# A change to a kernel

A Trainium2 kernel in raw Bass. Each change is traced through the code before it is run; then its result is given, and at the end why.

## The inputs

From the reference program:

~~~python
D_MODEL = 1024
BATCH = 1
SEQ = 256
DEPTH = 2
N_MIXERS = 4
D_FF = 2816
EPS = 1e-6
S5_GROUP = 16
S5_GROUPS = D_MODEL // S5_GROUP
S5_STATE = 64
DT_MIN = 1e-3
DT_MAX = 1e-1
CONV_W = 31
GM_CHUNK = 128
GM_E = 2 * D_MODEL
GM_HEADS = 8
HEAD_DIM = 64
AT_HEADS = D_MODEL // HEAD_DIM
PATTERNS = ((128, 1), (512, 4), (2048, 16))
N_PATTERNS = len(PATTERNS)
BLOCK = 128
NUM_BUCKETS = 32
MAX_DISTANCE = 2048
N_A_LAYERS = DEPTH // 2
N_B_LAYERS = DEPTH - N_A_LAYERS
ALPHA = (2.0 * DEPTH) ** 0.25
BETA = (8.0 * DEPTH) ** -0.25
LN_EPS = 1e-5
NEG_INF = -1e30
RET_HEADS = 4
RET_QK_DIM = D_MODEL // RET_HEADS
RET_V_DIM = 2 * D_MODEL // RET_HEADS
RET_CHUNK = 128
RET_IN = 2 * RET_HEADS * RET_QK_DIM + 2 * RET_HEADS * RET_V_DIM
NSA_HEADS = 16
NSA_GROUPS = 4
NSA_REP = NSA_HEADS // NSA_GROUPS
NSA_HEAD_DIM = D_MODEL // NSA_HEADS
N_BRANCH = 3
CMP_STRIDE = 16
CMP_LEN = 2 * CMP_STRIDE
CMP_HIDDEN = 256
SLC_BLOCK = 64
SLC_TOPK = 16
WINDOW = 512
Q_BLOCK = 128
PEER_HEADS = 8
def setup_inputs(seed=0):
    out = dict(first_inputs(seed))
    for name, value in second_inputs(seed + 1).items():
        if name != "x":
            out[name + "_2"] = value
    return out
def setup_inputs(seed=0):
    import zlib
    import numpy as np
    out = dict(_drawn_inputs(seed))
    spreads = {}
    factors = {'s5_a_re': 200.0,
     's5_b_glu': 8.0,
     'cv_b_in': 6.198,
     'cv_dw_b': 3.854,
     'cv_ln_b': 6.541,
     'cv_b_out': 4.499,
     'ada_b_2': 3.247,
     'kv_ada_b_2': 29.218,
     'cmp_pe_2': 8.0,
     'cmp_b1_2': 64.0,
     's5_a_im': 15.884,
     's5_log_dt': 15.933,
     's5_b_re': 23.762,
     's5_b_im': 24.406,
     's5_c_re': 23.658,
     's5_c_im': 24.693}
    for name, (base, spread) in spreads.items():
        noise = np.random.default_rng([zlib.crc32(name.encode()), seed]).standard_normal(out[name].shape)
        drawn = base * np.exp(spread * noise) if base else spread * noise
        out[name] = jnp.asarray(drawn.astype(out[name].dtype))
    for name, factor in factors.items():
        out[name] = (out[name] * factor).astype(out[name].dtype)
    return out
~~~

## The kernel

This version passes the check below. Parts that the changes do not touch are left out, as marked.

~~~python
from contextlib import ExitStack, contextmanager, nullcontext
import numpy as np
import concourse.bass as bass
from concourse import mybir
ALU = mybir.AluOpType
ACT = mybir.ActivationFunctionType
AX = mybir.AxisListType
F32 = mybir.dt.float32
F32R = mybir.dt.float32r
U32 = mybir.dt.uint32
I32 = mybir.dt.int32
P = 128
D = 1024
KC = D // P
T = 256
TT = T // P
FF = 2816
TILE = 1024
# ... lines 19 to 27 left out
NG, NR, HD = 4, 4, 64
NH = NG * NR
CS, CL, CHID = 16, 32, 256
NCMP = T // CS - 1
PH, PK, PTOP = 8, 128, 16
# ... lines 33 to 44 left out
STATE, GH = 64, 16
# ... lines 46 to 66 left out
class Ring:
    def __init__(self, k, total):
# ... lines 69 to 73 left out
        self.early = k.nc.alloc_semaphore("early")
# ... lines 75 to 79 left out
    def part(self, n, half, lo):
        return self.k.parts[:, (2 * n + half) % HALVES, lo, :]
# ... lines 82 to 85 left out
    def wait_used(self, eng, n, more=0):
# ... lines 87 to 104 left out
    def stream(self, sp, early=(), late=()):
        for dst, src in early:
# ... lines 107 to 123 left out
        for dst, src in late:
# ... lines 125 to 152 left out
    k.cleared = list(sems.values())
class Steps:
    def __init__(self, eng, sem):
        self.eng, self.sem, self.n = eng, sem, 0
    def done(self, ins):
        ins.then_inc(self.sem, 1)
        self.n += 1
    def wait(self):
        self.eng.wait_ge(self.sem, self.n)
# ... lines 162 to 182 left out
def bc(ap, shape):
    return ap.broadcast_to(shape)
def rows_to_columns(k, src):
    with stage(k, "turned hi") as (s, block):
# ... lines 187 to 197 left out
        two = lambda ap: ap.rearrange("p (c t) -> p c t", c=2)
# ... lines 199 to 209 left out
def split_columns(k, src, n=KC):
# ... lines 211 to 226 left out
def part(k, lo, n, m):
    return k.hT[:, lo, :, :].rearrange("p c t -> p (c t)")[:, 0:n * m].rearrange("p (c t) -> p c t", c=n)
def products(pe, out, a, b, start, stop):
    for x, y in ((0, 0), (0, 1), (1, 0)):
        last = pe.matmul(out, a(x), b(y), start=start and x + y == 0, stop=stop and x == 1)
    return last
# ... lines 233 to 238 left out
        rows = out.rearrange("(a p) n -> p a n", p=P)
# ... lines 240 to 302 left out
        self.k, self.s, self.last = k, s, last
# ... lines 304 to 359 left out
class Entry:
# ... lines 361 to 364 left out
    bank = (0, 1, 2, 2, 3, 3, 7, 7)
# ... lines 366 to 440 left out
    def enter(self, s, block, first, done):
# ... lines 442 to 450 left out
        bank = (0, 1, 2, 2, 3, 3, 7, 7)
# ... lines 452 to 480 left out
        def _(v):
# ... lines 482 to 484 left out
            def gain(tt, h):
                src = half(k.tmp[:, tt, :], h) if self.bias else k.ps[:, 2 * tt + h, :]
# ... lines 487 to 533 left out
class ModEntry:
# ... lines 535 to 538 left out
    def leave(self, s, block, last, stored=None):
# ... lines 540 to 603 left out
    def enter(self, s, block, first, done):
# ... lines 605 to 648 left out
        def _(v):
# ... lines 650 to 657 left out
            elif ln:
# ... lines 659 to 661 left out
                def moments(tt):
# ... lines 663 to 666 left out
                    st.wait()
# ... lines 668 to 679 left out
                v.tensor_scalar(k.x[:, 1, :], k.x[:, 1, :], aggr(1)[:, 0:1], inv(1), ALU.subtract, ALU.mult).then_inc(s["e_normed"], 1)
# ... lines 681 to 694 left out
            for kc in range(KC):
# ... lines 696 to 700 left out
                v.tensor_tensor(k.hT[:, 1, kc, :], self.value(kc), k.hT[:, 0, kc, :].bitcast(F32), ALU.subtract).then_inc(s["e_lo"], 1)
# ... lines 702 to 721 left out
    def rows(self, v, s, f):
        k = self.k
        if self.ln and 2 <= f < 2 + 2 * TT:
            n, tt = (f - 2) // TT, (f - 2) % TT
            if n:
                v.wait_ge(s["e_rows"], tt + 1)
            v.tensor_tensor(k.x[:, tt, :], k.x[:, tt, :], ln_row(k, 1 + n), ALU.add if n else ALU.mult).then_inc(s["e_rows"], 1)
# ... lines 729 to 732 left out
class SplitEntry:
    sems = "e_sum e_func e_hi e_lo"
    def __init__(self, k, src, other=None):
        self.k, self.src, self.other, self.more = k, src, other, None
    def enter(self, s, block, first, done):
        k, src, other = self.k, self.src, self.other
        @block.scalar
        def _(act):
            def gelu(kc):
                act.wait_ge(s["e_sum"], kc + 1)
                act.activation(src[:, kc, :], src[:, kc, :], ACT.Gelu_apprx_tanh).then_inc(s["e_func"], 1)
# ... lines 744 to 747 left out
            for kc in range(KC):
# ... lines 749 to 752 left out
                act.activation(k.hT[:, 0, kc, :], src[:, kc, :], ACT.Copy).then_inc(s["e_hi"], 1)
# ... lines 754 to 756 left out
        def _(v):
            def add(kc):
                v.tensor_tensor(src[:, kc, :], src[:, kc, :], other[:, kc, :], ALU.add).then_inc(s["e_sum"], 1)
# ... lines 760 to 764 left out
            for kc in range(KC):
# ... lines 766 to 768 left out
                v.tensor_tensor(k.hT[:, 1, kc, :], src[:, kc, :], k.hT[:, 0, kc, :].bitcast(F32), ALU.subtract).then_inc(s["e_lo"], 1)
def warm(k, pe, tile, n):
    hi = k.w.part(tile, 0, 0)
    for j in range(n):
        pe.matmul(k.ps[:, 6 + j % 2, :], hi[:, 0:P], hi, start=True, stop=True)
def splitting(k, block, first, n, after=None, act_first=None, entry=None, ahead=0, beside=None, leave=None, root=True):
    done = k.w.split_before(first)
    done_hi = max(done, 2) if entry else done
    if isinstance(entry, SplitEntry):
        done = max(done, 1)
# ... lines 779 to 820 left out
        last = products(pe, out, lambda lo: k.w.part(n, half, lo)[:, q * P:(q + 1) * P],
                        lambda lo: k.hT[:, lo, kc, :], start=kc == 0, stop=kc == KC - 1)
# ... lines 823 to 835 left out
def paired_column_product(k, pe, n, out, i=0, columns=None):
    for half in range(2):
        k.w.wait_split(pe, n, half, i)
        for q in range(KC // 2):
            kc = half * (KC // 2) + q
            hi, lo = (k.w.part(n, half, p)[:, q * P:(q + 1) * P] for p in range(2))
# ... lines 842 to 853 left out
        for tt in range(TT):
# ... lines 855 to 857 left out
    for tt in range(TT):
# ... lines 859 to 870 left out
def project_columns(k, n, evacuate, early=(), entry=None, ahead=0, finish=None, root=True):
# ... lines 872 to 896 left out
        splitting(k, block, first, n, after, entry=entry, ahead=ahead, beside=beside, root=root)
# ... lines 898 to 928 left out
        splitting(k, block, first, n, after if evacuate else None, ahead=ahead, entry=entry,
                  beside=beside and (lambda v, f: beside(v, s["beside"], f)), leave=leave)
# ... lines 931 to 935 left out
        self.k, self.row, self.rows, self.n = k, first_row, rows, KC * rows
# ... lines 937 to 977 left out
class ModSums:
    def __init__(self, k, parts, kept, bank, norms, s):
        self.k, self.kept, self.bank, self.norms, self.s = k, kept, bank, norms, s
        self.rows = [(p.row + r, p.acc[r]) for p in parts for r in range(p.rows)]
# ... lines 982 to 999 left out
    def scalar(self, act, between=None):
        k = self.k
        for half in range(2):
            act.wait_ge(self.s["m_summed"], half + 1)
            act.activation(self.kept[:, half * HALF:(half + 1) * HALF], k.ps[0:MOD_ROWS, self.bank + half, :],
                           ACT.Copy).then_inc(self.s["m_out"], 1)
# ... lines 1006 to 1011 left out
        act.activation(k.mod_cols[:, KC * self.first:KC * (self.first + len(self.rows))].rearrange("p (n c) -> p n c", c=KC),
                       k.ps[:, self.bank, 0:KC * MOD_ROWS].rearrange("p (c n) -> p n c", c=KC)[:, 0:len(self.rows), :],
                       ACT.Copy).then_inc(self.s["m_columns"], 1)
# ... lines 1015 to 1033 left out
class HeldUps:
    def __init__(self, k, n, func, dst, bank, s):
        self.k, self.n, self.func, self.dst, self.bank, self.s = k, n, func, dst, bank, s
        self.first = k.w.take(n)
    def tensor(self, pe, last=False):
# ... lines 1039 to 1046 left out
    def store(self, act, f):
        self.k.w.wait_used(act, self.first + f)
        act.activation(self.dst[:, f, :], self.k.ps[:, self.bank + (f + 1) % 2, 0:T], self.func).then_inc(self.s["h_stored"], 1)
# ... lines 1050 to 1056 left out
def held_downs(k, items, src, s, block, lo_in_order, summed, ready, gelus, weights):
# ... lines 1058 to 1086 left out
    def _(pool):
        def item(f, j):
# ... lines 1089 to 1092 left out
            pool.tensor_tensor(k.gatedT[:, j % 2, 0, :], a, bc(k.iota[:, 0:1], [P, T]), ALU.subtract).then_inc(s["held_hi"], 1)
            pool.wait_ge(s["held_hi"], f + 1)
            pool.tensor_tensor(k.gatedT[:, j % 2, 1, :], a, k.gatedT[:, j % 2, 0, :].bitcast(F32),
                               ALU.subtract).then_inc(s["held"], 1)
        for f in range(items):
            item(f, f % 2)
def gated_mlp(k, items, ups, func, factor, early=(), start=True, beside=None, entry=None, ahead=0, late=(), paired=True, within=None, ready=None, leave=None):
    per = ups + 1
    deep = 4 // ups if paired else 4
    def bank(j, u):
# ... lines 1103 to 1109 left out
    done = k.w.split_before(first)
# ... lines 1111 to 1113 left out
    with (nullcontext(within) if within else stage(k, " ".join(names))) as (s, block):
# ... lines 1115 to 1177 left out
        def splits(eng, split, post, done, close=None):
# ... lines 1179 to 1183 left out
            def one(g, j, i):
                early = known(g) and g == 0
# ... lines 1186 to 1245 left out
        def _(pool):
            def item(f, j, i):
# ... lines 1248 to 1252 left out
                pool.tensor_tensor(k.gatedT[:, j % 2, 0, :], k.acted[:, j % 2, :], bc(k.iota[:, 0:1], [P, T]),
                                   ALU.subtract).then_inc(s["gated_hi"], 1)
                pool.wait_ge(s["gated_hi"], f + 1)
                pool.tensor_tensor(k.gatedT[:, j % 2, 1, :], k.acted[:, j % 2, :], k.gatedT[:, j % 2, 0, :].bitcast(F32),
                                   ALU.subtract).then_inc(s["gated"], 1)
# ... lines 1258 to 1262 left out
def ffn(k, i, j, entry, leave, early=(), beside=None, ahead=1, paired=True):
# ... lines 1264 to 1290 left out
class ScanTables:
# ... lines 1292 to 1308 left out
    def scalar(self, act, n, s):
# ... lines 1310 to 1318 left out
        if n == 3:
            act.wait_ge(s["bc_in"], 64)
            for h in range(2):
                ps, cs = slice(64 * h, 64 * h + 64), slice(GH * h, GH * h + GH)
# ... lines 1323 to 1332 left out
    def place(self, act, s, b, part):
# ... lines 1334 to 1337 left out
        for dst, at, h in self.places[b]:
            ps = slice(64 * h, 64 * h + 64)
            act.activation(dst[part][ps, :, at:at + GH], self.sums[b % 2][part][ps], ACT.Copy).then_inc(s["placed"], 1)
# ... lines 1341 to 1347 left out
    def work(self, v, s):
# ... lines 1349 to 1351 left out
        tt = lambda o, a, b, op: st.link(v.tensor_tensor(q(o), q(a), q(b), op))
# ... lines 1353 to 1389 left out
        def times_step(o, a):
# ... lines 1391 to 1393 left out
            st.wait()
# ... lines 1395 to 1402 left out
        def product(b, src, factor, before, negative):
# ... lines 1404 to 1409 left out
            st.wait()
# ... lines 1411 to 1414 left out
            st.wait()
# ... lines 1416 to 1423 left out
            st.wait()
# ... lines 1425 to 1441 left out
        for n in range(6):
            m = 1 << n
            lo, hi = slice(0, m), slice(m, 2 * m)
# ... lines 1445 to 1447 left out
            st.wait()
# ... lines 1449 to 1452 left out
            st.wait()
# ... lines 1454 to 1459 left out
            st.wait()
# ... lines 1461 to 1470 left out
def s5(k, entry, leave):
# ... lines 1472 to 1475 left out
    with stage(k, "stored g_turned g_act g_dve moved " + entry.sems) as (s, block):
# ... lines 1477 to 1482 left out
        def _(pe):
# ... lines 1484 to 1487 left out
            for n, (part, g) in enumerate(batches):
# ... lines 1489 to 1492 left out
                last.then_inc(s["g_turned"], 1)
            warm(k, pe, first, 18)
        def put(n):
            part, g = batches[n]
            return into[part][:, 4 * g:4 * g + 4, :].rearrange("p s m -> p (s m)"), k.ps[:, n % 4, :]
        def after(act, f):
            k.w.wait_used(act, first + f)
            act.activation(at.u[:, f, :], k.ps[:, 4 + f % 4, 0:T], ACT.Copy).then_inc(s["stored"], 1)
        splitting(k, block, first, KC, after, entry=entry)
# ... lines 1502 to 1505 left out
        def _(act):
            act.wait_ge(s["stored"], KC)
            for n in range(0, 16, 2):
                act.wait_ge(s["g_turned"], n + 1)
                act.activation(*put(n), ACT.Copy).then_inc(s["g_act"], 1)
                act.activation(*moves(KC - 2)[n], ACT.Copy)
        @block.vector
        def _(v):
            v.wait_ge(s["stored"], KC)
            for n in range(1, 16, 2):
                v.wait_ge(s["g_turned"], n + 1)
# ... lines 1517 to 1538 left out
    with stage(k, "v_ready v_read dve mult_ready zed by_sin s_real s_ready m_ready m_zeroed m_stored y_ready y_read") as (s, block):
# ... lines 1540 to 1543 left out
        def _(pe):
# ... lines 1545 to 1592 left out
            hi = k.w.part(ahead, 0, 0)
            for j in range(14):
                pe.matmul(k.ps[:, j % 2, :], hi[:, 0:P], hi, start=True, stop=True)
        two = lambda ap: ap.rearrange("p (n t) -> p n t", n=2)
        @block.vector
        def _(v):
# ... lines 1599 to 1601 left out
            def by_cos(g):
# ... lines 1603 to 1607 left out
                v.tensor_tensor(two(at.work[g % 3]), two(k.ps[:, g % 4, :]), angle(at.cos, g), ALU.mult).then_inc(s["v_read"], 1)
            by_cos(0)
            for g in range(groups):
# ... lines 1611 to 1613 left out
                v.tensor_tensor(two(z), two(k.ps[:, g % 4, :]), angle(at.sin, g), ALU.mult).then_inc(s["v_read"], 1)
# ... lines 1615 to 1617 left out
                st.wait()
# ... lines 1619 to 1625 left out
                st.wait()
                st.link(v.tensor_tensor(two(a), two(z), angle(at.cos, g), ALU.mult))
                v.tensor_tensor(two(z), two(z), angle(at.sin, g), ALU.mult).then_inc(s["by_sin"], 1)
# ... lines 1629 to 1636 left out
        def _(pool):
            mult = at.mult.rearrange("p (s q) -> p s q", q=NQ)
            def turn(g):
                if g:
                    pool.wait_ge(s["zed"], g)
                pool.tensor_copy(mult[:, :, 1:NQ], bc(at.mag4[:, 4 * g:4 * g + 4].unsqueeze(2), [P, 4, NQ - 1])).then_inc(s["mult_ready"], 1)
# ... lines 1643 to 1656 left out
            def states(g):
                a, z = at.work[g % 3], at.z[g % 2]
                pool.wait_ge(s["by_sin"], g + 1)
                pool.tensor_tensor(a[:, 0:T], a[:, 0:T], z[:, T:2 * T], ALU.subtract).then_inc(s["s_real"], 1)
# ... lines 1661 to 1705 left out
def conv(k, mods, entry, leave):
# ... lines 1707 to 1726 left out
    done = k.w.split_before(first)
    names = "stored zero_v zero_p gated_v gated_p tap_v product tap_p diagonal tap_t chunk_v chunk_p chunk_t mean_in centred squared_ var_in rooted inverse normed "
    with stage(k, names + Entry.sems + " " + MOD_SEMS) as (s, block):
# ... lines 1730 to 1838 left out
        def _(v):
# ... lines 1840 to 1865 left out
            for c in range(KC):
                if c == 0:
                    v.wait_ge(s["mean_in"], 1)
                v.tensor_tensor(z[:, c, :], z[:, c, :], mean, ALU.subtract).then_inc(s["centred"], 1)
# ... lines 1870 to 1933 left out
def retention_core(k, mods, qk, val, gate, dec, leave):
# ... lines 1935 to 1940 left out
    done = k.w.split_before(first)
# ... lines 1942 to 1947 left out
    bank = lambda h, tt: 4 + 2 * (h % 2) + tt
# ... lines 1949 to 1952 left out
    with stage(k, names + LEAVE_SEMS) as (s, block):
# ... lines 1954 to 1959 left out
        def _(pe):
            def score(h):
                for c in range(2):
                    pe.matmul(k.ps[:, h, 0:T], qk[:, 8 + 2 * h + c, 0:P], qk[:, 2 * h + c, :], start=c == 0, stop=c == 1)
                for c in range(2):
                    last = pe.matmul(k.ps[:, h, T:T + P], qk[:, 8 + 2 * h + c, P:T], qk[:, 2 * h + c, P:T],
                                     start=c == 0, stop=c == 1)
                last.then_inc(s["scored"], 1)
# ... lines 1968 to 1976 left out
            def turn(h):
                pe.wait_ge(s["scaled"], 2 * h + 2)
# ... lines 1979 to 2013 left out
                                       (s["lo"], kc + 1)) for kc in (n_tiles - 2, n_tiles - 1)],
                              lambda tt, half: k.ps[:, 2 * tt + half, :], s)
        @block.scalar
        def _(act):
            def scale(h):
# ... lines 2019 to 2021 left out
                for tt in range(TT):
                    act.wait_ge(s["centred"], 2 * h + tt + 1)
                    act.activation(columns(h, tt), columns(h, tt), ACT.Copy,
                                   scale=inverse(h)[:, tt:tt + 1]).then_inc(s["scaled"], 1)
            def columns_hi(h):
                act.wait_ge(s["turned"], h + 1)
                for kc in range(4 * h, 4 * h + 4):
                    if kc >= KC:
                        k.w.wait_used(act, first + kc - KC)
                    act.activation(k.hT[:, 0, kc % KC, :], turned(kc), ACT.Copy).then_inc(s["hi"], 1)
# ... lines 2032 to 2057 left out
        def _(v):
            st = Steps(v, s["dve"])
            for h in range(RH):
                v.wait_ge(s["scored"], h + 1)
                v.tensor_tensor(prob[:, h, :], k.ps[:, h, 0:384], dec[:, h, :], ALU.mult).then_inc(s["decayed"], 1)
            def moments(h):
# ... lines 2064 to 2066 left out
                st.wait()
# ... lines 2068 to 2072 left out
                st.wait()
                v.wait_ge(s["moments"], h + 1)
                for tt in range(TT):
                    v.scalar_tensor_tensor(columns(h, tt), k.ps[:, bank(h, tt), :], aggr(h, tt)[:, 0:1],
                                           gate[:, tt, 512 * h:512 * h + 512], ALU.subtract, ALU.mult).then_inc(s["centred"], 1)
# ... lines 2078 to 2080 left out
            def columns_lo(h):
                for kc in range(4 * h, 4 * h + 4):
                    v.wait_ge(s["hi"], 2 * (kc // 2) + 2)
                    v.tensor_tensor(k.hT[:, 1, kc % KC, :], turned(kc), k.hT[:, 0, kc % KC, :].bitcast(F32),
                                    ALU.subtract).then_inc(s["lo"], 1)
# ... lines 2086 to 2097 left out
def peer(k, layer, entry, late, ahead, leave):
    big = k.big
    qT = big[:, 0:4096].rearrange("p (c t) -> p c t", c=16)
    keys = big[:, 4096:6144].rearrange("p (c n) -> p c n", c=16)
# ... lines 2102 to 2125 left out
    with stage(k, PEER_SEMS) as (s, block):
# ... lines 2127 to 2136 left out
        def _(pe):
            for tt in range(TT):
                for g in range(4):
# ... lines 2140 to 2144 left out
                    last.then_inc(s["scored"], 1)
# ... lines 2146 to 2153 left out
        def _(act):
            for n in range(8):
                if n == 4:
                    beside.scalar(act, 0, 1)
                act.wait_ge(s["scored"], n + 1)
                act.activation(sc_[:, n // 4, 4 * (n % 4):4 * (n % 4) + 4, :].rearrange("p c n -> p (c n)"),
                               k.ps[:, n % 4, :], ACT.Copy).then_inc(s["stored"], 1)
            beside.scalar(act, 1, HELD_EXP)
            act.wait_ge(s["maxed"], 1)
            act.activation(cv, cv, ACT.Exp).then_inc(s["exped"], 1)
# ... lines 2164 to 2167 left out
        def _(v):
            st = Steps(v, s["dve"])
            def best16(rows, stored=None):
# ... lines 2171 to 2174 left out
                st.wait()
                for r, vo, io in rows:
                    st.done(v.max_index(io[:, 0:8], vo[:, 0:8], r))
                st.wait()
                for r, vo, io in rows:
                    st.done(v.match_replace(r, vo[:, 0:8], r, -3.0e38))
                st.wait()
                for r, vo, io in rows:
                    st.done(v.max(vo[:, 8:16], r))
                st.wait()
                for r, vo, io in rows:
                    st.done(v.max_index(io[:, 8:16], vo[:, 8:16], r))
                st.wait()
# ... lines 2188 to 2198 left out
            st.wait()
# ... lines 2200 to 2205 left out
            v.tensor_tensor(cvf, cvf, bc(sm[:, 0:16].unsqueeze(2), [P, TT * PH, PTOP]), ALU.subtract).then_inc(s["maxed"], 1)
            st.link(v.tensor_copy(caf, ci))
            def select(side, op, keys_, values):
                for tt in range(TT):
                    st.wait()
# ... lines 2211 to 2218 left out
            st.wait()
# ... lines 2220 to 2226 left out
            st.wait()
            v.wait_ge(s["exped"], 1)
            st.link(v.tensor_reduce(sm[:, 16:32], cvf, AX.X, ALU.add))
            st.link(v.reciprocal(sm[:, 16:32], sm[:, 16:32]))
            v.tensor_tensor(pick[:, 2].rearrange("p t (h n) -> p (t h) n", h=PH), cvf,
                            bc(sm[:, 16:32].unsqueeze(2), [P, TT * PH, PTOP]), ALU.mult).then_inc(s["picked"], 1)
# ... lines 2233 to 2254 left out
        def bank(e):
# ... lines 2256 to 2265 left out
        def weigh_extra(v, e):
# ... lines 2267 to 2269 left out
            v.tensor_tensor(dst, dst, bank(e)[:, 0:STEP * whole_from(e)], ALU.mult).then_inc(s["extra_weighted"], 1)
# ... lines 2271 to 2276 left out
        def _(v):
            def weigh(g):
                v.wait_ge(s["act_stored"], g + 1)
                dst = tokens(g, slice(unheld(g), PK))
                v.tensor_tensor(dst, dst, scattered(g)[:, unheld(g):, :], ALU.mult).then_inc(s["weighted"], 1)
# ... lines 2282 to 2325 left out
        def _(act):
            def store(g):
                act.wait_ge(s["scattered"], g + 1)
                act.activation(tokens(g, slice(0, unheld(g))), scattered(g)[:, 0:unheld(g), :], ACT.Copy).then_inc(s["act_stored"], 1)
# ... lines 2330 to 2374 left out
def shared_kv(k, entry):
# ... lines 2376 to 2415 left out
        splitting(k, block, first, 4, after, ahead=1, beside=beside)
# ... lines 2417 to 2421 left out
    done = k.w.split_before(first)
# ... lines 2423 to 2425 left out
    with stage(k, "blocks_hi blocks_lo w2_in rows turned gelued spread zeroed multiplied") as (s, block):
# ... lines 2427 to 2432 left out
        def _(pe):
            for c in range(2):
                pe.wait_ge(s["blocks_lo"], c + 1)
                for q in range(4):
                    for half in range(2):
                        n = first + 4 * c + q
                        k.w.wait_split(pe, n, half)
                        for m in range(2):
                            mm = 4 * q + 2 * half + m
                            last = products(pe, k.ps[0:NB, c, 0:CHID], lambda lo: part(k, lo, 32, NB)[:, 16 * c + mm, :],
                                            lambda lo: k.w.part(n, half, lo)[:, m * CHID:(m + 1) * CHID], mm == 0, mm == 15)
# ... lines 2444 to 2455 left out
            for g in range(NG):
# ... lines 2457 to 2461 left out
        def _(act):
            for c in range(2):
                act.activation(blocks(0, c), blk[:, c], ACT.Copy).then_inc(s["blocks_hi"], 1)
            for f in range(done, 8):
                k.w.split_hi(act, first + f)
            for c in range(2):
# ... lines 2468 to 2470 left out
                act.activation(hrow[0:NB, c, :], k.ps[0:NB, c, 0:CHID], ACT.Copy).then_inc(s["rows"], 1)
# ... lines 2472 to 2475 left out
                                   bias=col(k, "cmp_b1", 2 * c + h)).then_inc(s["gelued"], 1)
            act.wait_ge(s["multiplied"], 1)
            act.activation(k.kcT[:, :], k.ps[:, 4, 0:NB], ACT.Copy)
            act.wait_ge(s["multiplied"], 2)
            act.activation(k.vc[:, :], k.ps[:, 5, 0:NG * HD], ACT.Copy)
        @block.vector
        def _(v):
            for c in range(2):
                v.wait_ge(s["blocks_hi"], c + 1)
                v.tensor_tensor(blocks(1, c), blk[:, c], blocks(0, c).bitcast(F32), ALU.subtract).then_inc(s["blocks_lo"], 1)
            for f in range(done, 9):
                k.w.split_lo(v, first + f)
            v.memset(big[:, 4608:5632], 0.0).then_inc(s["zeroed"], 1)
            v.wait_ge(s["zeroed"], 1)
            v.wait_ge(s["gelued"], 4)
            for h in range(2):
                last = v.tensor_copy(hidv[:, h, :, :, 0:NCMP],
                                     bc(hid[:, 1, h, :].rearrange("p (g n) -> p g n", g=NG).unsqueeze(2),
                                        [P, NG, NR, NCMP]))
                if h == 0:
# ... lines 2496 to 2502 stand in the diff
    qT = view(0, KC, T)
    oT = view(2048, KC, T)
    gates = view(4096, TT, 48)
    mask = big[:, 4352:4608]
    cmask = view(4608, TT, NCMP)
    small = view(4640, HEADS_BUFS, 16)
    gT = big[:, 4800:4800 + T]
    pr = view(6144, HEADS_BUFS, 512)
    prT = view(8192, HEADS_BUFS, 512)
    keys_of = k.hT.rearrange("p a c t -> p (a c t)").rearrange("p (a g b t) -> p a g b t", a=2, g=NG, b=2)
    csT = [big[:, 23040 + 1024 * n:24064 + 1024 * n].rearrange("p (g e q) -> p g e q", g=NG, e=2) for n in range(TT)]
    cs = [view(11328 + 256 * n, NH, 16) for n in range(TT)]
    cst = [big[:, 12352 + 64 * n:12416 + 64 * n] for n in range(TT)]
    cs4 = [view(12480 + 512 * n, NH, 32) for n in range(TT)]
    val2 = big[:, 20480:22528].rearrange("p (t g n) -> p t g n", t=TT, n=2 * HD)
    vc2 = view(22528, NG, 2 * HD)
    keys_c = big[:, 15104:15104 + P + NCMP * NG]
    def keep(act, f, ps):
        if f == 0:
            return act.activation(gT, ps, ACT.Sigmoid)
        return act.activation(qT[:, f - 1, :], ps, ACT.Copy, scale=float(HD) ** -0.5)
    project_columns(k, KC + 1, keep, [(mask, k.dram["mask"]), (cmask, k.dram["cmask"])], entry=SplitEntry(k, other_columns(k)),
                    ahead=1, root=False)
    spare = k.w.next + 1
    def queries_of(qt, fours, lo):
        if fours == 0 and qt == 0:
            return k.gatedT[:, lo, :, :].rearrange("p a t -> p (a t)").rearrange("p (c t) -> p c t", c=4)
        return k.w.part(spare, fours if qt else 0, lo).rearrange("p (c t) -> p c t", c=4)
    def keys_from(g):
        return k.kT[:, g::NG, :], [keys_of[:, lo, g] for lo in range(2)]
    def queries_from(qt, fours):
        return qT[:, 4 * fours:4 * fours + 4, P * qt:P * qt + P], [queries_of(qt, fours, lo) for lo in range(2)]
    gate = lambda qt: gates[:, qt, :].rearrange("p (h b) -> p b h", b=3)
    items = [(qt, h) for qt in (1, 0) for h in range(NH)]
    n_items = len(items)
    wide = lambda qt: P * (qt + 1)
    rows = lambda h: slice(64 * (h % 2), 64 * (h % 2) + 64)
# ... lines 2540 to 2546 stand in the diff
        def _(sp):
            k.w.stream(sp)
        @block.tensor
        def _(pe):
            def gates_turn():
                for tt in range(TT):
                    last = pe.transpose(k.ps[:, 1, 64 * tt:64 * tt + 48], gT[0:48, tt * P:(tt + 1) * P], k.ident[0:48, 0:48])
                last.then_inc(s["g_turned"], 1)
            def compressed(qt):
                for h in range(NH):
                    last = pe.matmul(k.ps[:, 4 * (1 - qt) + 2 + h % 2, 16 * h:16 * h + P], qT[rows(h), h // 2, queries(qt)],
                                     keys_c[rows(h), NCMP * (h // NR):NCMP * (h // NR) + P], start=True, stop=True)
                last.then_inc(s["c_scored"], 1)
# ... lines 2560 to 2591 stand in the diff
                for n in range(2 * wide(qt) // P):
                    last = pe.transpose(k.ps[:, 6 + i % 2, n * P:(n + 1) * P], pr[:, i % HEADS_BUFS, n * P:(n + 1) * P], k.ident[:, :])
                last.then_inc(s["turned"], 1)
            def values(p):
                i = 2 * p
                qt, h = items[i]
                g, nk = h // NR, wide(qt)
# ... lines 2599 to 2606 stand in the diff
                m = i % HEADS_BUFS
                for b in range(2):
                    for kt in range(qt + 1):
                        pe.matmul(out, val2[:, kt, NG * b + g],
                                  prT[:, m:m + 2, b * nk + kt * P:b * nk + kt * P + P], start=b == 0 and kt == 0, stop=False)
                j = slice(32 * (h % NR), 32 * (h % NR) + 64)
# ... lines 2613 to 2632 stand in the diff
            def highest(i):
                qt, h = items[i]
                nk, m = wide(qt), i % HEADS_BUFS
                block_ = two(score_bank(i), qt)[:, :, nk - P:nk]
                v.wait_ge(s["scored"], i + 1)
                st.link(v.tensor_tensor(block_, block_, bc(mask[:, T - P:T].unsqueeze(1), [P, 2, P]), ALU.add))
                st.link(v.tensor_reduce(small[:, m, 0:2], two(score_bank(i), qt), AX.X, ALU.max))
                v.tensor_scalar(small[:, m, 2:4], small[:, m, 0:2], -1.0, None, ALU.mult).then_inc(s["minned"], 1)
            def scaled(i):
                qt, h = items[i]
                m = i % HEADS_BUFS
# ... lines 2644 to 2657 stand in the diff
            def c_weights(n, qt):
                c = cs[qt][:, :, 0:NCMP]
                v.wait_ge(s["c_exped"], n + 1)
                c_st.link(v.tensor_reduce(cst[qt][:, 16:32], c, AX.X, ALU.add))
# ... lines 2662 to 2667 stand in the diff
                v.wait_ge(s["c_turned"], n + 1)
# ... lines 2669 to 2718 stand in the diff
                m = i % HEADS_BUFS
                pool.wait_ge(s["scaled"], i + 1)
                pool.tensor_tensor(two(pr[:, m], qt), two(pr[:, m], qt),
                                   bc(small[:, m, 8:10].unsqueeze(2), [P, 2, wide(qt)]), ALU.mult).then_inc(s["weighed"], 1)
            def early(fours):
                src, (hi, lo) = queries_from(0, fours)
                if fours:
                    pool.wait_ge(s["scored"], 8)
# ... lines 2727 to 2744 stand in the diff
            def expose(i):
                qt, h = items[i]
                nk, m = wide(qt), i % HEADS_BUFS
                act.wait_ge(s["minned"], i + 1)
                if i >= HEADS_BUFS:
                    act.wait_ge(s["turned"], i - HEADS_BUFS + 1)
                for b in range(2):
                    act.activation(pr[:, m, b * nk:(b + 1) * nk], score_bank(i)[:, b * nk:(b + 1) * nk], ACT.Exp,
                                   bias=small[:, m, 2 + b:3 + b], accum_out=small[:, m, 4 + b:5 + b]).then_inc(s["exped"], 1)
            def c_expose(n, qt):
                act.wait_ge(s["c_maxed"], n + 1)
                act.activation(cs[qt][:, :, 0:NCMP], cs[qt][:, :, 0:NCMP], ACT.Exp).then_inc(s["c_exped"], 1)
            def keys_high(g):
                src, (hi, lo) = keys_from(g)
                act.activation(hi, src, ACT.Copy).then_inc(s["keys_hi"], 1)
            def queries_high(fours):
                src, (hi, lo) = queries_from(1, fours)
                act.activation(hi, src, ACT.Copy).then_inc(s["queries_hi"], 1)
            keys_high(0)
            queries_high(0)
            keys_high(1)
# ... lines 2766 to 2778 stand in the diff
                    qt, h = items[j]
                    act.wait_ge(s["turned"], j + 1)
                    if j >= HEADS_BUFS:
                        act.wait_ge(s["summed"], (j - HEADS_BUFS) // 2 + 1)
                    act.activation(prT[:, j % HEADS_BUFS, 0:2 * wide(qt)], k.ps[:, 6 + j % 2, 0:2 * wide(qt)],
                                   ACT.Copy).then_inc(s["back"], 1)
                j = i - 5
                if j >= 0 and j % 2 == 0 and j + 1 < n_items:
                    qt, h = items[j]
                    act.wait_ge(s["summed"], j // 2 + 1)
                    for e in range(2):
                        last = act.activation(oT[rows(e), h // 2, queries(qt)], k.ps[rows(e), (j // 2) % 2, e * P:(e + 1) * P],
                                              ACT.Copy)
                    last.then_inc(s["stored"], 1)
    project_rows(k, ahead=1, late=ln_loads(k, 10, "10"), entry=SplitEntry(k, oT), leave=leave)
def build(nc, dram, out, total):
    with ExitStack() as ctx:
        def sb(name, shape, dt=F32):
            return ctx.enter_context(nc.sbuf_tensor(name, shape, dt))
        k = Kernel()
        k.nc, k.stages, k.dram = nc, 0, dram
        k.cleared = []
        k.ring = sb("ring", [P, RING, TILE])
        k.x = sb("x", [P, TT, D])
        k.hT = sb("hT", [P, 2, KC, T], F32R)
        k.parts = sb("parts", [P, HALVES, 2, HALF], F32R)
        k.tmp = sb("tmp", [P, TT, D])
        k.big_t = sb("big", [P, PK * T])
        k.big = k.big_t[:, :]
# ... lines 2808 to 2820 left out
        k.ps = ctx.enter_context(nc.psum_tensor("ps", [P, 8, 512], F32))
# ... lines 2822 to 2878 left out
def row_tiles(w):
    nk, g = w.shape[0] // P, w.shape[1] // TILE
# ... lines 2881 to 2886 left out
def lay_out(a):
# ... lines 2888 to 2907 left out
    both = column_tiles(a["cv_w_in"][0])
# ... lines 2909 to 2938 left out
    rows = [a["norm_post"].reshape(6, D), a["cv_b_out"].reshape(1, D)]
# ... lines 2940 to 2942 left out
    rows = np.concatenate(rows)
# ... lines 2944 to 2948 left out
    keys = a["peer_keys_2"].reshape(2, 16, PK, P).transpose(0, 3, 1, 2)
# ... lines 2950 to 2989 left out
~~~

## The check

Each version is built for the chip and then run in the instruction-level simulator with its race detector on. The run must end, and the outputs must be finite and agree with the reference within bounds. A version can fail by a data race, a semaphore race, a deadlock, NaN or inf, wrong values, a read of memory that it has not written, or a refusal by the build. The simulator fills memory that was never written with NaN and refuses most reads of bytes that still belong to an earlier tile.

## Change 1, to the kernel above

~~~diff
--- before.py
+++ after.py
@@ -2496,7 +2496,7 @@
                     last.then_inc(s["zeroed"], 1)
             v.wait_ge(s["zeroed"], 2)
             last.then_inc(s["spread"], 1)
-HEADS_BUFS = 4
+HEADS_BUFS, UNREAD = 4, 6
 def nsa(k, leave):
     big = k.big
     view = lambda at, c, n: big[:, at:at + c * n].rearrange("p (c t) -> p c t", c=c)
@@ -2540,7 +2540,7 @@
     queries = lambda qt: slice(P * qt, P * qt + P)
     score_bank = lambda i: k.ps[:, 2 + (i + 2) % 4, :]
     two = lambda ap, qt: ap[:, 0:2 * wide(qt)].rearrange("p (b n) -> p b n", b=2)
-    names = ("keys_hi keys_lo queries_hi queries_lo early_hi early_lo doubled cleared g_turned g_kept c_scored c_maxed c_exped c_picked c_turned c_kept c_dve scored dve minned exped scaled "
+    names = ("keys_hi keys_lo queries_hi queries_lo early_hi early_lo doubled cleared cleared4 g_turned g_kept c_scored c_read c_maxed c_exped c_picked c_turned c_kept c_dve scored dve minned exped scaled "
              "weighed turned back summed stored")
     with stage(k, names) as (s, block):
         @block.sync
@@ -2560,32 +2560,37 @@
             def compressed_turn(n, qt):
                 pe.wait_ge(s["c_picked"], n + 1)
                 for g in range(NG):
-                    last = pe.transpose(k.ps[:, n, g * P:(g + 1) * P],
+                    last = pe.transpose(k.ps[:, g // 2, T + g % 2 * P:T + g % 2 * P + P],
                                         cs4[qt][:, 4 * g:4 * g + 4, :].rearrange("p h n -> p (h n)"), k.ident[:, :])
                 last.then_inc(s["c_turned"], 1)
-            def score(i):
+            def scores(i):
                 qt, h = items[i]
                 nk = wide(qt)
                 if i == 2:
-                    pe.wait_ge(s["c_maxed"], 1)
+                    pe.wait_ge(s["c_read"], 2)
                 if i >= 4:
-                    pe.wait_ge(s["exped"], 2 * (i - 3))
+                    pe.wait_ge(s["exped"], 2 * (i - 2))
                 if qt:
                     pe.wait_ge(s["keys_lo"], h // NR + 1)
                     if h % 8 == 0:
                         pe.wait_ge(s["queries_lo"], h // 8 + 1)
                 elif h % 8 == 0:
                     pe.wait_ge(s["early_lo"], h // 8 + 1)
-                q = lambda lo: queries_of(qt, h // 8, lo)[rows(h), h // 2 % 4, :]
-                if qt:
-                    out, keys = score_bank(i), lambda lo: keys_of[rows(h), lo, h // NR].rearrange("p b n -> p (b n)")
-                else:
-                    out, keys = two(score_bank(i), qt), lambda lo: keys_of[rows(h), lo, h // NR, :, 0:nk]
-                products(pe, out, q, keys, True, True).then_inc(s["scored"], 1)
+                for x, y in ((0, 0), (0, 1), (1, 0)):
+                    for j in (i, i + 1):
+                        h = items[j][1]
+                        q = queries_of(qt, h // 8, x)[rows(h), h // 2 % 4, :]
+                        if qt:
+                            out, keys = score_bank(j), keys_of[rows(h), y, h // NR].rearrange("p b n -> p (b n)")
+                        else:
+                            out, keys = two(score_bank(j), qt), keys_of[rows(h), y, h // NR, :, 0:nk]
+                        last = pe.matmul(out, q, keys, start=x + y == 0, stop=x == 1)
+                        if x == 1:
+                            last.then_inc(s["scored"], 1)
             def turn(i):
                 qt, h = items[i]
                 if i == 0:
-                    pe.wait_ge(s["c_maxed"], 2)
+                    pe.wait_ge(s["c_read"], 4)
                 pe.wait_ge(s["weighed"], i + 1)
                 if i >= 2:
                     pe.wait_ge(s["back"], i - 1)
@@ -2599,8 +2604,8 @@
                 pe.wait_ge(s["back"], i + 2)
                 if p == 0:
                     pe.wait_ge(s["doubled"], TT + 1)
-                if p < TT:
-                    pe.wait_ge(s["c_kept"], NR * (p + 1))
+                if h == 0:
+                    pe.wait_ge(s["c_kept"], NR * (TT - qt))
                 if p >= 2:
                     pe.wait_ge(s["stored"], p - 1)
                 out = k.ps[:, p % 2, 0:2 * P].rearrange("p (e q) -> p e q", e=2)
@@ -2613,20 +2618,31 @@
                 pe.matmul(out, vc2[j, g], csT[qt][j, g], start=False, stop=True).then_inc(s["summed"], 1)
             gates_turn()
             compressed(1)
-            score(0)
-            score(1)
+            scores(0)
             compressed(0)
+            scores(2)
+            hi = k.w.part(k.w.next, 0, 0)
+            for _ in range(UNREAD):
+                pe.matmul(k.ps[:, 0, :], hi[:, 0:P], hi, start=True, stop=True)
             for i in range(n_items + 3):
-                if i + 2 < n_items:
-                    score(i + 2)
-                if i == 2:
+                if i % 2 == 0 and 4 <= i + 2 < n_items:
+                    scores(i + 2)
+                if i == 3:
                     compressed_turn(0, 1)
-                if i == 3:
+                if i == 11:
                     compressed_turn(1, 0)
                 if 1 <= i <= n_items:
                     turn(i - 1)
                 if i >= 4 and i % 2 == 0:
                     values((i - 4) // 2)
+        def keys_low(eng, g):
+            eng.wait_ge(s["keys_hi"], g + 1)
+            src, (hi, lo) = keys_from(g)
+            eng.tensor_tensor(lo, src, hi.bitcast(F32), ALU.subtract).then_inc(s["keys_lo"], 1)
+        def queries_low(eng, fours):
+            eng.wait_ge(s["queries_hi"], fours + 1)
+            src, (hi, lo) = queries_from(1, fours)
+            eng.tensor_tensor(lo, src, hi.bitcast(F32), ALU.subtract).then_inc(s["queries_lo"], 1)
         @block.vector
         def _(v):
             c_st, st = Steps(v, s["c_dve"]), Steps(v, s["dve"])
@@ -2644,14 +2660,16 @@
                 v.wait_ge(s["exped"], 2 * i + 2)
                 st.link(v.reciprocal(small[:, m, 6:8], small[:, m, 4:6]))
                 v.tensor_tensor(small[:, m, 8:10], small[:, m, 6:8], gate(qt)[:, 1:3, h], ALU.mult).then_inc(s["scaled"], 1)
-            def c_highest(n, qt):
+            def c_read(n, qt):
                 bank = 4 * (1 - qt) + 2
                 v.wait_ge(s["c_scored"], n + 1)
                 c = cs[qt][:, :, 0:NCMP]
                 for odd in range(2):
-                    c_st.done(v.tensor_tensor(c[:, odd::2], k.ps[:, bank + odd, 0:T].rearrange("p (h n) -> p h n", n=16)[:, odd::2, 0:NCMP],
-                                              bc(cmask[:, qt, :].unsqueeze(1), [P, NH // 2, NCMP]), ALU.add))
-                c_st.wait()
+                    v.tensor_tensor(c[:, odd::2], k.ps[:, bank + odd, 0:T].rearrange("p (h n) -> p h n", n=16)[:, odd::2, 0:NCMP],
+                                    bc(cmask[:, qt, :].unsqueeze(1), [P, NH // 2, NCMP]), ALU.add).then_inc(s["c_read"], 1)
+            def c_highest(n, qt):
+                c = cs[qt][:, :, 0:NCMP]
+                v.wait_ge(s["c_read"], 2 * n + 2)
                 c_st.link(v.tensor_reduce(cst[qt][:, 0:16], c, AX.X, ALU.max))
                 c_st.link(v.tensor_scalar(cst[qt][:, 0:16], cst[qt][:, 0:16], -1.0e29, None, ALU.max))
                 v.tensor_tensor(c, c, bc(cst[qt][:, 0:16].unsqueeze(2), [P, NH, NCMP]), ALU.subtract).then_inc(s["c_maxed"], 1)
@@ -2662,6 +2680,7 @@
                 c_st.link(v.tensor_scalar(cst[qt][:, 16:32], cst[qt][:, 16:32], 1.0e-30, None, ALU.max))
                 c_st.link(v.reciprocal(cst[qt][:, 32:48], cst[qt][:, 16:32]))
                 c_st.link(v.tensor_tensor(cst[qt][:, 48:64], cst[qt][:, 32:48], gate(qt)[:, 0], ALU.mult))
+                v.wait_ge(s["cleared4"], TT)
                 v.tensor_tensor(cs4[qt][:, :, 0:NCMP], c, bc(cst[qt][:, 48:64].unsqueeze(2), [P, NH, NCMP]),
                                 ALU.mult).then_inc(s["c_picked"], 1)
             def c_keep(n, qt, js):
@@ -2669,50 +2688,48 @@
                 v.wait_ge(s["cleared"], TT)
                 for j in js:
                     r = slice(32 * j, 32 * j + 32)
-                    v.tensor_copy(csT[qt][r, :, j % 2], k.ps[r, n, :].rearrange("p (g q) -> p g q", g=NG)).then_inc(s["c_kept"], 1)
-            def keys_low(g):
-                v.wait_ge(s["keys_hi"], g + 1)
-                src, (hi, lo) = keys_from(g)
-                v.tensor_tensor(lo, src, hi.bitcast(F32), ALU.subtract).then_inc(s["keys_lo"], 1)
-            def queries_low(fours):
-                v.wait_ge(s["queries_hi"], fours + 1)
-                src, (hi, lo) = queries_from(1, fours)
-                v.tensor_tensor(lo, src, hi.bitcast(F32), ALU.subtract).then_inc(s["queries_lo"], 1)
-            keys_low(0)
-            queries_low(0)
+                    v.tensor_copy(csT[qt][r, :, j % 2].rearrange("p (b g) q -> p b g q", b=2),
+                                  k.ps[r, 0:2, T:2 * T].rearrange("p b (g q) -> p b g q", g=2)).then_inc(s["c_kept"], 1)
+            keys_low(v, 0)
+            queries_low(v, 0)
             v.wait_ge(s["g_turned"], 1)
             v.tensor_copy(gates, k.ps[:, 1, 0:P].rearrange("p (t n) -> p t n", t=TT)[:, :, 0:48]).then_inc(s["g_kept"], 1)
-            for qt in range(TT):
-                c_st.done(v.memset(cs4[qt], 0.0))
-            c_highest(0, 1)
+            c_read(0, 1)
             highest(0)
             highest(1)
+            c_read(1, 0)
             v.wait_ge(s["g_kept"], 1)
             scaled(0)
-            c_highest(1, 0)
             scaled(1)
             highest(2)
-            c_weights(0, 1)
-            keys_low(1)
+            c_highest(0, 1)
             highest(3)
             scaled(2)
-            c_weights(1, 0)
-            for i in range(3, n_items):
-                if i + 1 < n_items:
-                    highest(i + 1)
-                if i == 3 or i == 8:
-                    keys_low(2 if i == 3 else 3)
-                if i == 3:
-                    queries_low(1)
-                if i == 4 or i == 6:
-                    c_keep((i - 4) // 2, 1 - (i - 4) // 2, (0, 1))
-                if i == 5 or i == 7:
-                    c_keep((i - 5) // 2, 1 - (i - 5) // 2, (2, 3))
+            c_weights(0, 1)
+            scaled(3)
+            for i in range(4, n_items, 2):
+                highest(i)
+                if i == 4:
+                    c_keep(0, 1, (0, 1))
+                if i == 8:
+                    c_highest(1, 0)
+                if i == 14:
+                    c_keep(1, 0, (0, 1))
+                highest(i + 1)
                 scaled(i)
+                if i == 4:
+                    c_keep(0, 1, (2, 3))
+                if i == 10:
+                    c_weights(1, 0)
+                if i == 16:
+                    c_keep(1, 0, (2, 3))
+                scaled(i + 1)
         @block.gpsimd
         def _(pool):
+            pool.wait_ge(s["keys_lo"], 1)
+            keys_low(pool, 1)
             for qt in range(TT):
-                pool.memset(csT[qt], 0.0).then_inc(s["cleared"], 1)
+                pool.memset(cs4[qt], 0.0).then_inc(s["cleared4"], 1)
             blocks = lambda ap: ap.rearrange("p (g n) -> p g n", n=HD)
             def weigh(i):
                 qt, h = items[i]
@@ -2727,18 +2744,27 @@
                 pool.tensor_tensor(hi, src, bc(k.iota[:, 0:1].unsqueeze(2), [P, 4, P]), ALU.subtract).then_inc(s["early_hi"], 1)
                 pool.wait_ge(s["early_hi"], fours + 1)
                 pool.tensor_tensor(lo, src, hi.bitcast(F32), ALU.subtract).then_inc(s["early_lo"], 1)
-            early(0)
             weigh(0)
             weigh(1)
+            for qt in range(TT):
+                pool.memset(csT[qt], 0.0).then_inc(s["cleared"], 1)
+            weigh(2)
+            keys_low(pool, 2)
+            weigh(3)
             for tt in range(TT):
                 pool.tensor_copy(val2[:, tt].rearrange("p g (e n) -> p g e n", e=2),
                                  bc(blocks(k.val[:, tt, :]).unsqueeze(2), [P, 2 * NG, 2, HD])).then_inc(s["doubled"], 1)
-                weigh(2 + tt)
+                weigh(4 + tt)
             pool.tensor_copy(vc2.rearrange("p g (e n) -> p g e n", e=2),
                              bc(blocks(k.vc).unsqueeze(2), [P, NG, 2, HD])).then_inc(s["doubled"], 1)
-            for i in range(2 + TT, n_items):
+            pool.wait_ge(s["queries_lo"], 1)
+            queries_low(pool, 1)
+            keys_low(pool, 3)
+            for i in range(6, n_items):
                 weigh(i)
-                if i == 10:
+                if i == 8:
+                    early(0)
+                if i == 11:
                     early(1)
         @block.scalar
         def _(act):
@@ -2766,13 +2792,14 @@
             for i in range(n_items + 5):
                 if i < n_items:
                     expose(i)
-                if i == 2:
+                if i == 1:
                     keys_high(2)
                     queries_high(1)
                 if i == 3:
                     keys_high(3)
-                if i == 1:
+                if i == 2:
                     c_expose(0, 1)
+                if i == 9:
                     c_expose(1, 0)
                 j = i - 2
                 if 0 <= j < n_items:
~~~

### Trace

1. Hunks in diff order.
 - `UNREAD = 6` is a new constant.
 - New semaphores: `cleared4` and `c_read`.
 - `compressed_turn` now writes columns 256:512 of PSUM banks 0 and 1 (it wrote the whole of bank n).
 - `score` becomes the pairwise `scores`, using banks 2 to 5 with new `c_read` and `exped` thresholds. `turn(0)` waits `c_read` 4.
 - `values` waits `c_kept` only at h == 0.
 - The PE loop is reordered, with six unread matmuls into bank 0 and `compressed_turn(1, 0)` moved to i == 11.
 - `keys_low` and `queries_low` take an engine.
 - DVE: `c_read` is split from `c_highest`, `c_weights` waits `cleared4`, `c_keep` reads banks 0:2 at T:2T, and the order changes.
 - Pool: `cs4` and `csT` memsets, low halves, and `early` moved.
 - ACT: `keys_high(2)`, `queries_high(1)` and `c_expose` moved.

2. Score banks: `2 + (i + 2) % 4` gives 4, 5, 2, 3 for i = 0..3. `compressed(1)` fills banks 2 and 3, and `compressed(0)` fills 6 and 7. `scores(2)` waits `c_read` 2, the two reads of banks 2 and 3. `turn(0)`, into bank 6, waits `c_read` 4. For i >= 4, `exped >= 2 * (i - 2)`: at i = 4 this is 4, so items 0 and 1 are exposed; at i = 30 it is 56, items 0..27. Both banks of each pair are free.

3. Does interleaving break the accumulation? Items i and i+1 use different banks. Each gets start at (0,0) and stop at (1,0), and `scored` is incremented once per item, in order. `h` is rebound, but a pair shares h // NR and h // 8. Closed.

4. Unread matmuls: they write bank 0 while DVE reads gates from bank 1, so there is no shared bank. `hi` is half 0 of tile `k.w.next`. `project_columns(... ahead=1)` is the call meant to split it, and `spare = k.w.next + 1` leaves it alone. The splitting body is left out.

5. Two engines raise `keys_lo`. Pool begins with `pool.wait_ge(s["keys_lo"], 1)`, so DVE's increment is first and Pool's give 2, 3, 4. Pool waits `queries_lo` 1 before its own increment gives 2. The PE thresholds h // NR + 1 and h // 8 + 1 have one meaning each. The operands are SBUF only, legal for GpSimd. No semaphore race.

6. Clearing: `cs4` is zeroed on Pool, and `c_weights` waits `cleared4` TT before writing 0:NCMP. The transpose follows `c_picked`, so the columns past NCMP are defined. `csT` is cleared before `c_keep` by `cleared` TT. `c_highest` reads `cs` after `c_read` 2n+2, that is 2 then 4. Closed.

7. Deadlock, first trips. PE i = 3 waits `c_picked` 1. DVE reaches `c_weights(0, 1)` after `scaled(2)`, which needs `expose(2)`. `c_expose(0, 1)` follows that on ACT and needs `c_maxed` 1, issued before `highest(3)`. PE i = 4 runs `values(0)` and waits `doubled` 3. Pool reaches that after `weigh(5)`, which needs `expose(5)`, hence `turned` 2 and the copy back of item 2 at `turned` 3, given by `turn(2)` at PE i = 3. `scores(4)` was issued at i = 2, so `highest(5)` can run. No cycle.

8. Middle trips. `scores(8)` at i = 6 needs `queries_lo` 2 and `keys_lo` 3, from Pool after `weigh(5)`. PE i = 11 needs `c_picked` 2. DVE issues it at i = 10 after `scaled(10)`, and ACT's `c_expose(1, 0)` at 9 needs `c_highest` at DVE 8. `scores(12)` was issued at PE 10. `scores(16)` at i = 14 needs `early_lo` 1, after `weigh(8)`. `values(8)` at i = 20 needs `c_kept` 8, from DVE 16. All are reachable.

9. Last trip: i = 30 issues `turn(29)` and `values(13)`; i = 34 issues `values(15)`. `scores(30)` is at i = 28. `weigh` covers 0..31 and `scaled` covers 0..31. Counts agree.

10. Shapes: `csT[qt][r, :, j % 2]` is [32, 4, 128], split to [32, 2, 2, 128]; the PSUM side is [32, 2, 256] split the same way. The transposes put g = 0, 1 in bank 0 at 256 and 384, and g = 2, 3 in bank 1. Order matches.

11. Who shares banks 0 and 1? `values(p)` writes `k.ps[:, p % 2, 0:2 * P]`, columns 0:256. ACT reads those columns back. The compressed transposes and `c_keep` use columns 256:512 of both banks. The bytes are disjoint, but the banks are the same. In the Trainium skill the PSUM page says any two engines on one bank and quadrant at once raise a collision, disjoint columns included, and that guarding must be by bank. Is everything ordered by bank?

12. First round: `compressed_turn(0, 1)` comes at i = 3, before any `values`, and `values(0)` has h == 0 and waits `c_kept` 4. The gates read of bank 1 precedes `c_picked` on DVE through `g_kept`. Ordered.

13. Second round, PE against ACT. PE i = 10 runs `values(3)` into bank 1. PE i = 11 transposes into banks 0 and 1, waiting only for `c_picked` 2. ACT reads bank 1 for p = 3 in its trip 11 (j = 6), after `summed` 4. `c_picked` 2 rests on `c_exped` 2 (trip 9) and `exped` 22 (`expose(10)`), both earlier on ACT than that read. The latest `stored` wait, in `values(3)`, is 2, which covers p = 0 and 1. Nothing orders the p = 3 read against the transposes for g = 2, 3.

14. Second round, PE against DVE. `c_keep(1, 0, (0, 1))` is at DVE trip 14 after `highest(14)`, which waits `scored` 15. PE gives that in `scores(14)` at i = 12, then issues `turn(11)` and `values(4)` into bank 0. The next are `values(5)` at i = 14, `values(6)` at 16 and `values(7)` at 18. Their h values are 8, 10, 12, 14, so `if h == 0:` skips the `c_kept` wait. Their waits are `back` i + 2 and `stored` p - 1, both from ACT. Could these imply the DVE copies? `values(6)` waits `back` 14, items through 13, whose chain passes `scaled(13)`, before DVE trip 14. So DVE's reads of banks 0 and 1 on quadrants 0 and 1 may run beside the PE writes of `values(4)` to `values(6)`. The (2, 3) copies at trip 16 may meet `values(7)`: its `back` 16 passes `scaled(15)`, still before them. The next wait naming `c_kept` is in `values(8)`.

15. Does the data survive if no collision occurs? A start clears bits over the bank, not data, and no group is open across the transposes. The values would be right, so the fault is the unordered bank access alone.

16. Ranking: the handshakes, counts and shapes close. The faults are the transposes of i = 11 against ACT's read of bank 1 (step 13), then `c_keep` against `values(4)` to `values(7)` (step 14). On a chip, whether the first collides depends on timing. The second leaves four copies over two banks beside a busy PE, so overlap is likely. Whether the detector applies the bank rule to disjoint columns is the remaining doubt. The check lists a data race as a failure, and the expected report is a PSUM bank conflict.

Verdict before the run: it fails with a data race (chance of passing: 36 in 100).

### Result

The version failed with a data race.

~~~text
PsumBankConflict: PSUM bank conflict (core 0): Activation READ(ps) and the earlier PE WRITE(ps) both use PSUM bank 1, partitions 0-31, and nothing orders them: the earlier instruction is PE instruction #12576 and engine Activation is only synchronized with PE instructions through #12572.
Prior Instruction I-22054 :  PE Matmult out=[dt.float32@ps_set+896:[[4096, 128], [1, 128]]] in=[dt.float32@ident_set:[[128, 128], [1, 128]], dt.float32@big_set+12864:[[32768, 128], [1, 128]]] start_tensor_calc=True stop_tensor_calc=True is_transpose=True tile_size=(128, 128) tile_position=(0, 0)  update:S[c_turned_21]++1
Current Instruction I-22857 : ACT Activation wait:S[summed_21]>=4 out=[dt.float32@big_set+2944:[[32768, 64], [1, 128]]] in=[dt.float32@ps_set+512:[[4096, 64], [1, 128]], 0, 1, 0] func=ActivationFunctionType.Copy 
~~~

## Trying a fix

Step 13 found it: PE #12576 is the last transpose of `compressed_turn(1, 0)`, in bank 1, and I-22857 is ACT's `summed` 4 read of `values(3)`. Nothing orders them. Step 14's `c_keep` reads beside `values(4)` to `values(7)` are the same slip and need ordering too.

~~~diff
--- before.py
+++ after.py
@@ -2605,6 +2605,6 @@
                 if p == 0:
                     pe.wait_ge(s["doubled"], TT + 1)
-                if h == 0:
-                    pe.wait_ge(s["c_kept"], NR * (TT - qt))
+                if p in (0, 4):
+                    pe.wait_ge(s["c_kept"], NR * (p // 4 + 1))
                 if p >= 2:
                     pe.wait_ge(s["stored"], p - 1)
@@ -2631,4 +2631,5 @@
                     compressed_turn(0, 1)
                 if i == 11:
+                    pe.wait_ge(s["stored"], 4)
                     compressed_turn(1, 0)
                 if 1 <= i <= n_items:
@@ -2714,5 +2715,5 @@
                 if i == 8:
                     c_highest(1, 0)
-                if i == 14:
+                if i == 12:
                     c_keep(1, 0, (0, 1))
                 highest(i + 1)
@@ -2722,5 +2723,5 @@
                 if i == 10:
                     c_weights(1, 0)
-                if i == 16:
+                if i == 12:
                     c_keep(1, 0, (2, 3))
                 scaled(i + 1)
~~~

`stored` 4 puts ACT's reads through p = 3 before the transposes; `c_kept` 8 puts all DVE copies before `values(4)`. The new risk is deadlock. ACT's trip 11 needs only `turned` 10 and `summed` 4, both issued by PE i = 10. DVE's trip 12 needs `scores(12)` and `expose(12)`, neither behind `values(4)`. Left at trip 16, the (2, 3) copies would wait for `scores(16)`, behind that wait. A later hidden fault remains possible. Chance of passing: 88 in 100.

The patched version passed the check.

The run bears out that the two waits and the moved copies together close the conflict without a deadlock; no part was tried alone, and the patched version was not run on a chip. The patch cures the fault and keeps the late second turn; the copies leave trips 14 and 16, and `values(4)` waits for them. "needs only" is false: `expose(11)` also waits for `minned` 12, from `highest(11)` at DVE trip 10. The try's range "`values(4)` to `values(7)`", taken from step 14, is too wide: in change 1 `values(7)` already came after every copy, since `turn(17)` before it waits for `weighed` 18, which follows `scaled(17)` and so the (2, 3) copies.

## Why change 1 failed

The rule is the Trainium skill's PSUM page's: guard by bank and quadrant. Before the change `compressed_turn` kept to bank n, the second turn came at i == 3, and `if p < TT:` made `values(1)` wait for all eight `c_kept` copies, so no `values` used bank 1 first. By that page, such accesses by two engines that overlap in time on a chip raise `PSUM_COLLISION` and mostly give the reader wrong data (not run).

The trace in hindsight. The forecast was right, and step 13 decided it. Step 8 is false where it says "`queries_lo` 2 and `keys_lo` 3, from Pool after `weigh(5)`": `keys_low(pool, 2)` stands between `weigh(2)` and `weigh(3)`, and only `queries_lo` 2 comes after `weigh(5)`. Step 4 leaves the split of `hi` to left-out lines. The result settles step 16's doubt: disjoint columns still conflict. Step 14 is false on `values(6)` beside the (0, 1) copies and on `values(7)` beside the (2, 3) copies, and step 16 repeats its range. It follows only the waits inside `values`: at i = 16 `turn(15)` first waits for `weighed` 16, which follows `scaled(15)` and so the (0, 1) copies, and at i = 18 `turn(17)` orders the (2, 3) copies in the same way. What follows from the code is that the (0, 1) copies may meet `values(4)` and `values(5)`, and the (2, 3) copies `values(6)`. No run reported this; the patched version rules it out because `values(4)` waits for `c_kept` 8.

To carry over. When a change moves PSUM scratch into unused columns of banks that are still in use, check the ordering of each scratch access, for each bank and quadrant, against every read and write there by another engine, earlier or later, since disjoint columns do not separate the accesses.
